# A change to a kernel

A Trainium2 kernel in Tile. Each change is traced through the code before it is run; then its result is given, and at the end why.

## The inputs

From the reference program:

~~~python
D_MODEL = 1024
BATCH = 1
SEQ = 1024
DEPTH = 1
HG_HEADS = 8
HG_DK = 128
HG_DV = D_MODEL // HG_HEADS
HG_KW = HG_HEADS * HG_DK
HG_VW = HG_HEADS * HG_DV
HG_CHUNK = 64
NSA_HEADS = 16
NSA_KV_HEADS = 4
NSA_GROUP = NSA_HEADS // NSA_KV_HEADS
NSA_DIM = 64
NSA_QW = NSA_HEADS * NSA_DIM
NSA_KVW = NSA_KV_HEADS * NSA_DIM
CMP_LEN = 32
CMP_STRIDE = 16
CMP_HIDDEN = 256
SEL_BLOCK = 64
SEL_TOPN = 8
SEL_FORCE = 1000.0
WINDOW = 512
NSA_Q_BLOCK = 32
ROPE_THETA = 10000.0
D_FF = ((8 * D_MODEL + 3 * 256 - 1) // (3 * 256)) * 256
DN_ALPHA = (2.0 * DEPTH) ** 0.25
DN_BETA = (8.0 * DEPTH) ** -0.25
LN_EPS = 1e-5
RMS_EPS = 1e-6
IN_SIZES = (HG_KW, HG_KW, HG_VW, HG_VW,
            NSA_QW, NSA_KVW, NSA_KVW, NSA_KVW, NSA_KVW, NSA_KVW, NSA_KVW,
            3 * NSA_HEADS, D_MODEL, D_MODEL)
IN_SPLITS = tuple(int(v) for v in np.cumsum(IN_SIZES)[:-1])
N_IN = int(sum(IN_SIZES))
kernel_name = 'hybrid_hgrn2_nsa_deepnorm_block'
_first_inputs = setup_inputs
~~~

The reference program's inputs, by name, type and shape:

~~~text
x: float32 [1, 1024, 1024]
positions: int32 [1, 1024]
w_in: float32 [1, 1024, 8752]
hg_lb_logits: float32 [2, 1024]
hg_norm_g: float32 [1, 128]
cmp_k_pos: float32 [1, 32, 64]
cmp_k_w1: float32 [1, 2048, 256]
cmp_k_b1: float32 [1, 256]
cmp_k_w2: float32 [1, 256, 64]
cmp_k_b2: float32 [1, 64]
cmp_v_pos: float32 [1, 32, 64]
cmp_v_w1: float32 [1, 2048, 256]
cmp_v_b1: float32 [1, 256]
cmp_v_w2: float32 [1, 256, 64]
cmp_v_b2: float32 [1, 64]
w_up_hg: float32 [1, 1024, 1024]
w_up_nsa: float32 [1, 1024, 1024]
w_o: float32 [1, 1024, 1024]
ln1_g: float32 [1, 1024]
ln1_b: float32 [1, 1024]
w_ffn_gate: float32 [1, 1024, 2816]
w_ffn_up: float32 [1, 1024, 2816]
w_ffn_down: float32 [1, 2816, 1024]
ln2_g: float32 [1, 1024]
ln2_b: float32 [1, 1024]
~~~

## The kernel

This version passes the check below. Parts that the changes do not touch are left out, as marked.

~~~python
import math
from contextlib import ExitStack, nullcontext
import numpy as np
import concourse.bass as bass
import concourse.tile as tile
from concourse import mybir
F32 = mybir.dt.float32
F32R = mybir.dt.float32r
I32 = mybir.dt.int32
AF = mybir.ActivationFunctionType
OP = mybir.AluOpType
AX = mybir.AxisListType
S = 1024
D = 1024
KT = D // 128
ST = S // 128
KV = 4
G = 4
HD = 64
HH = 8
FF = 2816
FT = FF // 128
ALPHA = 2.0 ** 0.25
NEG = -1e30
LN_EPS = 1e-5
# ... lines 26 to 31 stand in the diff
C_C0 = C_CM + 512
# ... lines 33 to 45 stand in the diff
    c[:, C_CB + 384:C_CB + 512] = tri
    c[:, C_WB:C_WB + 128] = np.where(j > i, np.float32(0), np.float32(NEG))
    c[:, C_WB + 512:C_WB + 640] = tri
    t = np.arange(8)[None, :, None] * 128 + np.arange(128)[:, None, None]
    n = np.arange(64)[None, None, :]
    ok = (16 * n + 31 <= t) & (n < 63)
    c[:, C_CM:C_CM + 512] = np.where(ok, np.float32(0), np.float32(NEG)).reshape(128, 512)
    c[:, C_C0:C_C0 + 64] = ok[:, 0].astype(np.float32)
    cur = t // 64
    k = np.arange(16)[None, None, :]
    forced = (k == 0) | (k == cur) | (k == cur - 1)
    fb = np.where(k <= cur, np.where(forced, np.float32(FORCE), np.float32(0)), np.float32(-1))
# ... lines 58 to 93 stand in the diff
    dbg = dbg or {}
    def copy(eng, o, i):
        if eng == "act":
            nc.scalar.copy(o, i)
        elif eng == "dve":
            nc.vector.tensor_copy(o, i)
        else:
            nc.gpsimd.tensor_copy(o, i)
# ... lines 102 to 104 left out
    def split(hi, lo, src, e1="act", e2="dve"):
        copy(e1, hi, src)
        sub(e2, lo, src, hi.bitcast(F32))
    def dma(o, i):
        o, i = (t.bitcast(F32) if t.dtype == F32R else t for t in (o, i))
        nc.sync.dma_start(o, i)
    def dmo(o, i):
        o, i = (t.bitcast(F32) if t.dtype == F32R else t for t in (o, i))
        nc.sync.dma_start(o, i)
    def mm3(ps, ah, al, bh, bl, start, stop):
        nc.tensor.matmul(ps, ah, bh, start=start, stop=False)
        nc.tensor.matmul(ps, ah, bl, start=False, stop=False)
        nc.tensor.matmul(ps, al, bh, start=False, stop=stop)
# ... lines 118 to 125 stand in the diff
        Rd = dram.tile([2, 2, 64, KV, 512], F32, name="Rd")
        Id = dram.tile([HH, 128, ST, 128], F32, name="Id")
        Gd = dram.tile([2, 8, 128, S], F32, name="Gd")
# ... lines 129 to 187 stand in the diff
            nc.vector.tensor_scalar(kk, kk, magic, None, op0=OP.subtract)
            rest = TWO_PI
# ... lines 190 to 195 left out
            lim = float(np.nextafter(np.float32(math.pi), np.float32(0)))
            nc.vector.tensor_scalar(ang, ang, lim, -lim, op0=OP.min, op1=OP.max)
            nc.scalar.activation(sinT, ang, AF.Sin)
            nc.scalar.activation(kk, ang, AF.Sin, scale=0.5)
# ... lines 200 to 212 stand in the diff
                    nc.vector.tensor_tensor(t[1], pb, sinT[:, sl], op=OP.mult)
                    nc.vector.tensor_tensor(t[2], pb, cosT[:, sl], op=OP.mult)
                    nc.gpsimd.tensor_tensor(t[0], t[0], t[1], op=OP.subtract)
# ... lines 216 to 222 stand in the diff
            def sink_q(kv):
                def f(half, y1, y2):
                    sl = slice(half * 512, half * 512 + 512)
                    for c, y in enumerate(halves(y1, y2)):
                        dmo(Qd[kv, 32 * c:32 * c + 32, :, sl].rearrange("d h s -> h d s"), y)
                return f
            def sink_k(br):
                def f(half, y1, y2):
                    sl = slice(half * 512, half * 512 + 512)
                    for c, y in enumerate(halves(y1, y2)):
                        r0 = 32 * (c % 2)
                        for rep in range(2):
                            dmo(Kd[br, :, c // 2, r0 + 64 * rep:r0 + 64 * rep + 32, sl], y)
                return f
            krt = [a0.tile([128, 2, 8, 64], F32, name=f"krt{j}", tag=f"krt{j}") for j in range(2)]
            def to_blocks(dst, half, src, eng):
                o = dst[:, :, :, half * 32:half * 32 + 32].rearrange("p a r m -> p m r a")
                i = src.rearrange("p (m r a) -> p m r a", r=8, a=2)
                for a in range(2):
                    if eng == "act":
                        nc.scalar.copy(o[:, :, :, a], i[:, :, :, a])
                    else:
                        nc.gpsimd.tensor_copy(o[:, :, :, a], i[:, :, :, a])
# ... lines 246 to 248 left out
            def compress_relay(kind):
                for j in range(2):
                    for a in range(2):
                        if kind == 0:
                            o = Rd[0, a, 32 * j:32 * j + 32].rearrange("d k x -> k d x")
                        else:
                            o = Rd[1, a, :, 2 * j:2 * j + 2].rearrange("d k x -> k d x")
                        dmo(o, krt[j][:, a].rearrange("p r m -> p (r m)"))
            def compress(kind, posT, w1, b1, w2, b2):
# ... lines 258 to 265 left out
                for a in range(2):
# ... lines 267 to 273 left out
                    kh = c0.tile([128, W + 8], F32R, name="kh")
                    kl = c0.tile([128, W + 8], F32R, name="kl")
                    split(kh, kl, kr)
                    def rhs(t, r):
# ... lines 278 to 290 stand in the diff
                                    a == 0 and r4 + r == 0, a == 1 and r4 + r == 7)
                hid = a0.tile([128, 2, KV * 64], F32, name="hid")
                for j in range(2):
                    sg = a0.tile([128, KV * 64], F32, name="sg")
# ... lines 295 to 298 left out
                if kind == 0:
# ... lines 300 to 302 left out
                    pk = ps0.tile([128, KV * 64], F32, name="hps0")
# ... lines 304 to 308 left out
                else:
                    b2r = a0.tile([1, 64], F32, name="b2r")
                    nc.sync.dma_start(b2r, b2.rearrange("d a -> a d"))
                    pv = ps0.tile([64, KV, 64], F32, name="hps0")
                    for kv in range(KV):
# ... lines 314 to 368 stand in the diff
                t = src
                nc.sync.dma_start(dbg[n], t if t.dtype == F32 else t.bitcast(F32))
# ... lines 371 to 384 stand in the diff
        lg = hc.tile([128, 2, HH], F32, name="lg")
        lt = hc.tile([128, 2, HH], F32, name="lt")
        ng = hc.tile([128, 1], F32, name="ng")
        nc.sync.dma_start(lg, lbl)
# ... lines 389 to 394 left out
        nc.vector.reciprocal(lt[:, 1], lt[:, 0])
        nc.vector.tensor_tensor(lb, lg[:, 0], lt[:, 1], op=OP.mult)
# ... lines 397 to 404 stand in the diff
        for j in range(2):
            a = hc.tile([128, 128], F32, name=f"at{j}")
            nc.vector.memset(a, 0.0)
            ats.append(a)
        def hgrn_head(h):
            vi = h1.tile([128, ST, 128], F32, name="vi")
            dma(vi, Id[h])
# ... lines 412 to 425 stand in the diff
                sg = h1.tile([128, 512], F32, name="sg", tag="sg")
                nc.scalar.activation(sg, p, AF.Tanh, scale=0.5)
                T["g", half] = h1.tile([128, 512], F32, name="g", bufs=2)
                nc.vector.scalar_tensor_tensor(T["g", half], sg, 1.0, p, op0=OP.add, op1=OP.mult)
            for half in range(2):
                f = T["f", half]
                nc.vector.tensor_scalar(f, f, lb1[:, h:h + 1], lbm[:, h:h + 1], op0=OP.mult, op1=OP.add)
# ... lines 433 to 439 stand in the diff
                nc.vector.tensor_scalar(f, f, -1.0, 1.0, op0=OP.mult, op1=OP.add)
                nc.vector.tensor_tensor_scan(b, cs[:, C_RS:C_RS + 512], b, 0.0, op0=OP.mult, op1=OP.add)
                eb = h1.tile([128, 512], F32, name="eb")
# ... lines 443 to 452 left out
                p = psp.tile([128, 512], F32, name="pj")
# ... lines 454 to 458 left out
                pot = psp.tile([128, 512], F32, name="pj")
                for pr in range(4):
# ... lines 461 to 463 left out
                    pa, pk, pkv0, pkv1 = (hps[:, 128 * j:128 * j + 128] for j in range(4))
# ... lines 465 to 473 left out
                    for e in range(2):
# ... lines 475 to 480 left out
                        sn = h1.tile([128, 128], F32, name="st", bufs=2)
                        nc.vector.scalar_tensor_tensor(sn, st, eb[:, t0 + 63:t0 + 64], pkv,
                                                       op0=OP.mult, op1=OP.add)
                        st = sn
                nc.scalar.copy(o, pot)
                nc.scalar.activation(o2, pot, AF.Square)
# ... lines 487 to 496 stand in the diff
                for j in range(4):
                    nc.tensor.transpose(p[:, j * 128:j * 128 + 128],
                                        rs[:, half * 4 + j:half * 4 + j + 1].to_broadcast([128, 128]), ident)
                o, g = T["o", half], T["g", half]
                nc.vector.scalar_tensor_tensor(o, o, ng, p, op0=OP.mult, op1=OP.mult)
                nc.gpsimd.tensor_tensor(o, o, g, op=OP.mult)
# ... lines 503 to 509 stand in the diff
                sg = h1.tile([128, 512], F32, name="sgo", tag="sg")
                nc.scalar.activation(sg, p, AF.Tanh, scale=0.5)
                dmo(Gd[which, i, :, half * 512:half * 512 + 512], sg)
        def load_kv(kv):
# ... lines 514 to 525 left out
        def unit(kv, qt, KV_):
            Q = t1.tile([128, G, 128], F32R, name="Q", bufs=2)
            dma(Q, Qd[kv, :, :, qt * 128:qt * 128 + 128])
            gt = lambda br: gates[:, qt, br * 16 + kv * 4:br * 16 + kv * 4 + 4]
            pc = t1.tile([128, G, 64], F32, name="pc", bufs=2)
            for g2 in range(2):
                ps = pss.tile([128, 512], F32, name="sc")
# ... lines 533 to 541 left out
            sm = t1.tile([128, 8, G], F32, name="sm", bufs=2)
# ... lines 543 to 578 left out
            def branch(br):
# ... lines 580 to 593 left out
                mx = t1.tile([128, G, 2], F32, name="mx", bufs=2)
                Ps = []
                for g in range(G):
                    P = t1.tile([128, S if br == 0 else 640], F32, name=f"P{br}", bufs=4)
                    for pi in range(npc):
                        ps = pss.tile([128, 512], F32, name="sc")
# ... lines 600 to 610 left out
                        else:
                            m = bb[:, :w // 64, None].to_broadcast([128, w // 64, 64])
                            po = po.rearrange("p (b s) -> p b s", s=64)
                            pi_ = pi_.rearrange("p (b s) -> p b s", s=64)
# ... lines 615 to 631 stand in the diff
                for g in range(G):
                    nc.tensor.transpose(pt[:n, g * 128:g * 128 + 128], src(g), ident)
                ph = t1.tile([128, 512], F32R, name="ph", bufs=2)
                pl = t1.tile([128, 512], F32R, name="pl", bufs=2)
# ... lines 636 to 638 left out
            pv = psv.tile([128, 512], F32, name="pv")
            Pw, kw0, nw = branch(1)
            Psl, _, ns = branch(0)
# ... lines 642 to 645 left out
            for j in range(ns):
                pv_tile(pv, lambda g: Psl[g][:, j * 128:j * 128 + 128], 128, KV_["v", 0][:, j],
                        False, j == ns - 1)
            ob = t1.tile([64, 512], F32, name="ob")
            nc.scalar.copy(ob, pv[64:128])
# ... lines 651 to 745 stand in the diff
                nc.vector.bn_stats(st6[:, j], y[:, j * 512:j * 512 + 512])
            mv = pool.tile([128, 2], F32, name="mv")
# ... lines 748 to 754 left out
        def out_projection(st, c, cc, W):
            half, j = st // 4, st % 4
            xr = n3.tile([128, 512], F32, name="xr", bufs=3)
            dma(xr, xS[st, :, cc])
            p = ps3.tile([128, 512], F32, name="p3")
# ... lines 760 to 763 left out
        def first_norm(st):
            half, j = st // 4, st % 4
            if j == 0:
                hT.append((mt if half else accp).tile([128, 2, KT, 512], F32R, name="mt"))
# ... lines 768 to 774 stand in the diff
                    k = c * 4 + q
                    nc.tensor.transpose(p[:, q * 128:q * 128 + 128], hn[:, k * 128:k * 128 + 128], ident)
# ... lines 777 to 800 stand in the diff
            return
        w4 = p2.enter_context(tc.tile_pool(name="w4", bufs=2))
        n4 = p2.enter_context(tc.tile_pool(name="n4", bufs=1))
        psg = p2.enter_context(tc.tile_pool(name="psg", bufs=2, space=bass.MemoryType.PSUM))
# ... lines 805 to 807 left out
        for f0 in range(0, FT, GS):
            fs = range(f0, min(f0 + GS, FT))
            act, wd = {}, {}
            for f in fs:
# ... lines 812 to 815 left out
                    h = w4.tile([128, KT, 128], F32R, name="wh", bufs=3)
                    l = w4.tile([128, KT, 128], F32R, name="wl", bufs=3)
# ... lines 818 to 824 left out
                for half in range(2):
                    pg = psg.tile([128, 512], F32, name="pg")
                    pu = psg.tile([128, 512], F32, name="pu")
# ... lines 828 to 841 left out
            for st in range(ST):
                ss = slice(st * 128, st * 128 + 128)
                for c in range(2):
                    cc = slice(c * 512, c * 512 + 512)
# ... lines 846 to 855 left out
def arrange(i):
# ... lines 857 to 860 left out
    def tiles(m, n):
        r, c = m.shape
        return f(m.reshape(r // 128, 128, c // n, n).transpose(2, 1, 0, 3))
    def pos_t(p):
        return f(p.reshape(2, 8, 2, 64).transpose(2, 3, 0, 1).reshape(128, 16))
    a = dict(
# ... lines 867 to 880 stand in the diff
        a[p + "b1"] = f(g(f"cmp_{p}_b1")[0].reshape(2, 128).T)
        w2 = g(f"cmp_{p}_w2")[0].reshape(2, 128, 64).transpose(1, 0, 2)
        a[p + "w2"] = f(np.concatenate([w2, w2], 2))
        a[p + "b2"] = f(g(f"cmp_{p}_b2").reshape(64, 1))
    a["wuh"] = tiles(g("w_up_hg")[0], 128)
    a["wun"] = tiles(g("w_up_nsa")[0], 128)
    a["wo"] = tiles(g("w_o")[0], 512)
    a["ln1"] = f(np.concatenate([g("ln1_g"), g("ln1_b")], 1))
    a["wfg"] = tiles(g("w_ffn_gate")[0], 128)
    a["wfu"] = tiles(g("w_ffn_up")[0], 128)
# ... lines 891 to 897 stand in the diff
    from concourse.bass_utils import run_bass_kernel_spmd
    arr = arrange(inputs)
    nc = bacc.Bacc("TRN2", target_bir_lowering=False, num_devices=1)
    arrays, args = {}, []
    for n in NAMES:
        arrays[f"in_{n}_dram"] = arr[n]
        args.append(nc.dram_tensor(f"in_{n}_dram", arr[n].shape, mybir.dt.from_np(arr[n].dtype),
                                   kind="ExternalInput").ap())
    args.append(nc.dram_tensor("out_0_dram", (1, S, D), F32, kind="ExternalOutput").ap())
# ... lines 907 to 910 left out
~~~

## The check

Each version is built for the chip and then run in the instruction-level simulator with its race detector on. The run must end, and the outputs must be finite and agree with the reference within bounds. A version can fail by a data race, a semaphore race, a deadlock, NaN or inf, wrong values, a read of memory that it has not written, or a refusal by the build. The simulator fills memory that was never written with NaN and refuses most reads of bytes that still belong to an earlier tile. Tile gives a tile its slot at its first write; tiles of one tag take their slots in the order in which the code first writes them, while other ready work may be reordered; a deadlock over slots is found when the kernel is built. The race detector takes semaphore waits and drains, with what follows from them, as order. Queue order serves between TensorE's matmuls and transposes, except in the row-tile case below; on another engine it does not order a compute instruction's write after an earlier compute instruction's read, whatever the distance. It also counts as data races, when nothing orders them, two engines on one PSUM bank and 32-partition quadrant, reads included; two matmuls from different row tiles of one tiling mode into one bank and quadrant; and two Pool instructions in which different Q7 cores both read or both write the same 16 partitions, the cores being counted from each operand's start partition. A wait on an engine's compute instruction covers its earlier compute instructions. Most reads of SBUF or PSUM bytes last written under another tensor's name are refused, padding included.

## Change 1, to the kernel above

~~~diff
--- before.py
+++ after.py
@@ -26,6 +26,7 @@
 RMS_EPS = 1e-6
 FORCE = 1000.0
 TWO_PI = 2.0 * math.pi
+A_ID, A_ON, A_IF, A_N = 0, 128, 192, 193
 C_CB = 0
 C_WB = C_CB + 512
 C_CM = C_WB + 640
@@ -33,13 +34,13 @@
 C_FB = C_C0 + 64
 C_RS = C_FB + 128
 C_HM = C_RS + 512
-C_ON = C_HM + 128
-C_IF = C_ON + 128
-C_N = C_IF + 2
-def constant_table():
-    full = np.zeros((128, 128 + C_N), np.float32)
-    full[:, :128] = np.eye(128, dtype=np.float32)
-    c = full[:, 128:]
+C_N = C_HM + 128
+def constant_tables():
+    a = np.zeros((128, A_N), np.float32)
+    a[:, :128] = np.eye(128, dtype=np.float32)
+    a[:, A_ON:A_ON + 64] = 1.0
+    a[:, A_IF] = np.tile((10000.0 ** (-np.arange(32) / 32)).astype(np.float32), 4)
+    c = np.zeros((128, C_N), np.float32)
     i = np.arange(128)[:, None]
     j = np.arange(128)[None, :]
     tri = np.where(j > i, np.float32(NEG), np.float32(0))
@@ -58,36 +59,33 @@
     c[:, C_FB:C_FB + 128] = fb.reshape(128, 128)
     c[:, C_RS:C_RS + 512] = (np.arange(512) % 64 != 0).astype(np.float32)
     c[:, C_HM:C_HM + 128] = ((i // 64 == j // 64) & (i <= j)).astype(np.float32)
-    c[:, C_ON:C_ON + 128] = 1.0
-    half = 32
-    inv = (10000.0 ** (-np.arange(half) / half)).astype(np.float32)
-    c[:, C_IF] = np.tile(inv, 4)
-    c[:, C_IF + 1] = RMS_EPS
-    return full
+    return a, c
 def rope_columns(width):
     c = np.arange(width).reshape(-1, 4, 2, 32)
     return c.transpose(0, 2, 1, 3).reshape(-1)
 OFF = dict(zip(
     ["hq", "hf", "hi", "hg", "nq", "kc", "vc", "ks", "vs", "kw", "vw", "ng", "ga", "gb"],
     np.cumsum([0, 1024, 1024, 1024, 1024, 1024, 256, 256, 256, 256, 256, 256, 48, 1024])))
-CHUNKS = {}
-def chunk_columns():
-    cols = []
+def column_order():
+    r = rope_columns(256)
+    pairs, names = [], []
     def add(name, idx):
-        idx = np.asarray(idx).reshape(-1, 128)
-        CHUNKS[name] = (len(cols), len(idx))
-        cols.extend(idx)
-    r = rope_columns(256)
+        for n, c in enumerate(np.asarray(idx).reshape(-1, 256)):
+            pairs.append(c)
+            names.append((name, n))
+    add("vc", OFF["vc"] + np.arange(256))
     add("kc", OFF["kc"] + r)
-    add("vc", OFF["vc"] + np.arange(256))
     add("ks", OFF["ks"] + r)
     add("kw", OFF["kw"] + r)
     add("nq", OFF["nq"] + rope_columns(1024))
-    for n in ("hq", "hf", "hg", "ga", "gb"):
-        add(n, OFF[n] + np.arange(1024))
-    return np.concatenate(cols)
-CHUNK_COLS = chunk_columns()
-def body(tc, xT, xS, pos, cst, wT, wV, wI, wG, lbl, normg, kpos, kw1, kb1, kw2, kb2, vpos, vw1, vb1,
+    add("vs", OFF["vs"] + np.arange(256))
+    add("vw", OFF["vw"] + np.arange(256))
+    add("hi", OFF["hi"] + np.arange(1024))
+    singles = np.concatenate([OFF[n] + np.arange(1024) for n in ("hq", "hf", "hg", "ga", "gb")])
+    return np.concatenate(pairs), {k: n for n, k in enumerate(names)}, singles
+PAIR_COLS, PAIRS, SINGLE_COLS = column_order()
+SINGLES = {n: 8 * j for j, n in enumerate(("hq", "hf", "hg", "ga", "gb"))}
+def body(tc, xT, xS, pos, csa, csb, wA, wB, wG, lbl, normg, kpos, kw1, kb1, kw2, kb2, vpos, vw1, vb1,
          vw2, vb2, wuh, wun, wo, ln1, wfg, wfu, wfd, ln2, out, dbg=None):
     nc = tc.nc
     ctx = ExitStack()
@@ -118,8 +116,11 @@
     with ctx:
         const = ctx.enter_context(tc.tile_pool(name="const", bufs=1))
         dram = ctx.enter_context(tc.tile_pool(name="dram", bufs=1, space=bass.MemoryType.DRAM))
-        ident = const.tile([128, 128], F32, name="ident")
-        nc.sync.dma_start(ident, cst[:, :128])
+        ca = const.tile([128, A_N], F32, name="ca")
+        nc.sync.dma_start(ca, csa)
+        ident = ca[:, A_ID:A_ID + 128]
+        powc = const.tile([128, 1], F32, name="powc")
+        nc.vector.memset(powc, -0.5)
         Qd = dram.tile([KV, 128, G, S], F32, name="Qd")
         Kd = dram.tile([2, KV, 2, 128, S], F32, name="Kd")
         Vd = dram.tile([8, 128, ST, 128], F32, name="Vd")
@@ -129,59 +130,64 @@
         Md = dram.tile([8, 128, S], F32, name="Md")
         Ad = dram.tile([8, 128, S], F32, name="Ad")
         Bd = dram.tile([KV, G, HD, S], F32, name="Bd")
-        px = ExitStack()
-        kc_ = px.enter_context(tc.tile_pool(name="kc_", bufs=1))
-        cs = kc_.tile([128, C_N], F32, name="cs")
-        nc.sync.dma_start(cs, cst[:, 128:])
-        xp = px.enter_context(tc.tile_pool(name="xp", bufs=1))
-        wp = px.enter_context(tc.tile_pool(name="wp", bufs=2))
-        xh = xp.tile([128, KT, S], F32R, name="xh")
-        xl = xp.tile([128, KT, S], F32R, name="xl")
-        def weights(src, n, tag=""):
-            w = wp.tile([128, KT, n], F32, name="w" + tag)
-            dma(w, src)
-            h = wp.tile([128, KT, n], F32R, name="wh" + tag)
-            l = wp.tile([128, KT, n], F32R, name="wl" + tag)
-            split(h, l, w)
-            return h, l
-        def proj_T(ps, w, half):
-            h, l = w
-            sl = slice(half * 512, half * 512 + 512)
-            for k in range(KT):
-                mm3(ps, h[:, k], l[:, k], xh[:, k, sl], xl[:, k, sl], k == 0, k == KT - 1)
-        def chunk(name, i):
-            base, n = CHUNKS[name]
-            assert i < n
-            return weights(wT[base + i], 128)
+        pk = ExitStack()
+        kc_ = pk.enter_context(tc.tile_pool(name="kc_", bufs=1))
         gates = kc_.tile([128, ST, 48], F32, name="gates")
         KC = kc_.tile([128, 2, KV * 64], F32R, name="KC")
         VC = kc_.tile([64, KV, 128], F32R, name="VC")
+        px = ExitStack()
+        xp = px.enter_context(tc.tile_pool(name="xp", bufs=1, side="right"))
+        xh = xp.tile([128, KT, S], F32R, name="xh")
+        xl = xp.tile([128, KT, S], F32R, name="xl")
+        def chunk(pool, src, n, e1="act", e2="dve"):
+            w = pool.tile([128, KT, n], F32, name="w")
+            dma(w, src)
+            h = pool.tile([128, KT, n], F32R, name="wh")
+            l = pool.tile([128, KT, n], F32R, name="wl")
+            split(h, l, w, e1, e2)
+            return h, l
+        def proj_T(ps, w, half, c0=0):
+            h, l = w
+            sl = slice(half * 512, half * 512 + 512)
+            cc = slice(c0, c0 + 128)
+            for k in range(KT):
+                mm3(ps, h[:, k, cc], l[:, k, cc], xh[:, k, sl], xl[:, k, sl], k == 0, k == KT - 1)
         p0 = ExitStack()
         with p0:
+            wpa = p0.enter_context(tc.tile_pool(name="wpa", bufs=2, side="right"))
             a0 = p0.enter_context(tc.tile_pool(name="a0", bufs=1))
             a2 = p0.enter_context(tc.tile_pool(name="a2", bufs=2))
             ps0 = p0.enter_context(tc.tile_pool(name="ps0", bufs=1, space=bass.MemoryType.PSUM))
+            def pair(name, i=0):
+                return chunk(wpa, wA[PAIRS[name, i]], 256)
+            w_first = pair("vc")
+            cosT = a0.tile([128, S], F32, name="cosT")
+            sinT = a0.tile([128, S], F32, name="sinT")
+            pt = a0.tile([128, S], I32, name="pt", tag="krt0")
+            dma(pt, pos.to_broadcast([128, S]))
+            x0x = ExitStack()
+            x0 = x0x.enter_context(tc.tile_pool(name="x0", bufs=1))
+            xr = []
+            for k in range(0, KT, 2):
+                r = x0.tile([128, 2, S], F32, name=f"xr{k}")
+                dma(r, xT[:, k:k + 2])
+                xr += [r[:, 0], r[:, 1]]
             wg = a0.tile([128, KT, 48], F32, name="wg")
-            nc.scalar.dma_start(wg, wG)
+            dma(wg, wG)
             gp = ps0.tile([128, ST, 48], F32, name="gp")
             for k in range(KT):
-                xr = a2.tile([128, S], F32, name="xr", tag="xr")
-                dma(xr, xT[:, k])
-                split(xh[:, k], xl[:, k], xr)
+                split(xh[:, k], xl[:, k], xr[k], "act", "pool" if k % 4 == 3 else "dve")
                 for st in range(ST):
-                    nc.tensor.matmul(gp[:, st], xr[:, st * 128:st * 128 + 128], wg[:, k],
+                    nc.tensor.matmul(gp[:, st], xr[k][:, st * 128:st * 128 + 128], wg[:, k],
                                      start=(k == 0 and st == 0), stop=(k == KT - 1),
                                      skip_group_check=True)
             nc.scalar.activation(gates, gp, AF.Tanh, scale=0.5)
             nc.vector.tensor_scalar(gates, gates, 0.5, 0.5, op0=OP.mult, op1=OP.add)
-            cosT = a0.tile([128, S], F32, name="cosT")
-            sinT = a0.tile([128, S], F32, name="sinT")
-            pt = a0.tile([128, S], I32, name="pt", tag="krt0")
-            nc.sync.dma_start(pt, pos.to_broadcast([128, S]))
+            x0x.close()
             ang = a0.tile([128, S], F32, name="ang", tag="krt1")
-            kk = a2.tile([128, S], F32, name="kk", tag="xr")
+            kk = a0.tile([128, S], F32, name="kk")
             nc.vector.tensor_copy(ang, pt)
-            nc.vector.tensor_scalar(ang, ang, cs[:, C_IF:C_IF + 1], None, op0=OP.mult)
+            nc.vector.tensor_scalar(ang, ang, ca[:, A_IF:A_IF + 1], None, op0=OP.mult)
             magic = 1.5 * 2.0 ** 23
             nc.vector.tensor_scalar(kk, ang, 1.0 / TWO_PI, None, op0=OP.mult)
             nc.vector.tensor_scalar(kk, kk, magic, None, op0=OP.add)
@@ -200,13 +206,13 @@
             nc.vector.tensor_tensor(kk, kk, kk, op=OP.mult)
             nc.vector.tensor_scalar(cosT, kk, -2.0, 1.0, op0=OP.mult, op1=OP.add)
             def rope(name, i, sink):
-                A, B = chunk(name, 2 * i), chunk(name, 2 * i + 1)
+                w = pair(name, i)
                 for half in range(2):
                     sl = slice(half * 512, half * 512 + 512)
                     pa = ps0.tile([128, 512], F32, name="pa", bufs=2)
                     pb = ps0.tile([128, 512], F32, name="pb", bufs=2)
-                    proj_T(pa, A, half)
-                    proj_T(pb, B, half)
+                    proj_T(pa, w, half)
+                    proj_T(pb, w, half, 128)
                     t = [a2.tile([128, 512], F32, name=f"rt{j}") for j in range(4)]
                     nc.vector.tensor_tensor(t[0], pa, cosT[:, sl], op=OP.mult)
                     nc.vector.tensor_tensor(t[3], pa, sinT[:, sl], op=OP.mult)
@@ -216,7 +222,7 @@
                     nc.gpsimd.tensor_tensor(t[2], t[2], t[3], op=OP.add)
                     sink(half, t[0], t[2])
             def halves(y1, y2):
-                r = [a2.tile([128, 512], F32R, name=f"rh{j}") for j in range(4)]
+                r = [a2.tile([128, 512], F32R, name=f"rh{j}", bufs=1) for j in range(4)]
                 split(r[0], r[2], y1)
                 split(r[1], r[3], y2)
                 return r
@@ -278,13 +284,13 @@
                         o = r * 64 + a
                         return bass.AP(tensor=t.tensor, offset=t.offset + o,
                                        ap=[t.ap[0], [512, KV], [1, 64]])
-                    for r4 in range(0, 8, 4):
-                        w1r = c0.tile([128, 4, 256], F32, name="w1r")
-                        nc.sync.dma_start(w1r, w1[:, 8 * a + r4:8 * a + r4 + 4])
-                        w1h = c0.tile([128, 4, 256], F32R, name="w1h")
-                        w1l = c0.tile([128, 4, 256], F32R, name="w1l")
+                    for r4 in range(0, 8, 2):
+                        w1r = c0.tile([128, 2, 256], F32, name="w1r")
+                        nc.sync.dma_start(w1r, w1[:, 8 * a + r4:8 * a + r4 + 2])
+                        w1h = c0.tile([128, 2, 256], F32R, name="w1h")
+                        w1l = c0.tile([128, 2, 256], F32R, name="w1l")
                         split(w1h, w1l, w1r)
-                        for r in range(4):
+                        for r in range(2):
                             for j in range(2):
                                 js = slice(j * 128, j * 128 + 128)
                                 mm3(hps[j], w1h[:, r, js], w1l[:, r, js], rhs(kh, r4 + r), rhs(kl, r4 + r),
@@ -314,55 +320,54 @@
                         for j in range(2):
                             nc.tensor.matmul(pv[:, kv], hid[:, j, kv * 64:kv * 64 + 64],
                                              w2s[:, j, :64], start=j == 0, stop=False)
-                        nc.tensor.matmul(pv[:, kv], cs[0:1, C_ON:C_ON + 64], b2r,
+                        nc.tensor.matmul(pv[:, kv], ca[0:1, A_ON:A_ON + 64], b2r,
                                          start=False, stop=True)
                     vf = a0.tile([64, KV, 64], F32, name="vcf")
                     nc.scalar.copy(vf, pv)
                     split(VC[:, :, :64], VC[:, :, 64:], vf)
-            c0x = ExitStack()
-            c0 = c0x.enter_context(tc.tile_pool(name="c0", bufs=1))
+            c0 = p0.enter_context(tc.tile_pool(name="c0", bufs=1))
+            for half in range(2):
+                for j, nm in ((0, "pa"), (1, "pb")):
+                    pa = ps0.tile([128, 512], F32, name=nm, bufs=2)
+                    proj_T(pa, w_first, half, 128 * j)
+                    to_blocks(krt[j], half, pa, "act")
+            compress_relay(1)
             rope("kc", 0, sink_c)
             compress_relay(0)
-            for j in range(2):
-                w = chunk("vc", j)
-                for half in range(2):
-                    pa = ps0.tile([128, 512], F32, name="pa", bufs=2)
-                    proj_T(pa, w, half)
-                    to_blocks(krt[j], half, pa, "act")
-            compress_relay(1)
+            compress(1, vpos, vw1, vb1, vw2, vb2)
             rope("kw", 0, sink_k(1))
             compress(0, kpos, kw1, kb1, kw2, kb2)
             rope("ks", 0, sink_k(0))
-            compress(1, vpos, vw1, vb1, vw2, vb2)
-            def proj_S(w, st, pst):
-                h, l = w
-                sl = slice(st * 128, st * 128 + 128)
-                for k in range(KT):
-                    mm3(pst, xh[:, k, sl], xl[:, k, sl], h[:, k], l[:, k], k == 0, k == KT - 1)
-            c0x.close()
-            v0 = p0.enter_context(tc.tile_pool(name="v0", bufs=1))
-            for part in range(3):
-                src = wV if part == 0 else wI[part - 1]
-                wv = v0.tile([128, KT, 512], F32R, name="wvh")
-                wvl = v0.tile([128, KT, 512], F32R, name="wvl")
-                for k in range(KT):
-                    wr = v0.tile([128, 512], F32, name="wvr")
-                    dma(wr, src[:, k])
-                    split(wv[:, k], wvl[:, k], wr)
-                for st in range(ST):
-                    pst = ps0.tile([128, 512], F32, name="pa" if st % 2 else "pb", bufs=2)
-                    proj_S((wv, wvl), st, pst)
-                    if part == 0:
-                        vt = v0.tile([128, 8, 128], F32R, name="vt", tag="vt")
-                        split(vt[:, :, :64], vt[:, :, 64:], pst.rearrange("p (c d) -> p c d", d=64))
-                        dmo(Vd[:, :, st].rearrange("c p d -> p c d"), vt)
-                    else:
-                        it = v0.tile([128, 512], F32, name="it", tag="vt")
-                        copy("act", it, pst)
-                        dmo(Id[4 * (part - 1):4 * part, :, st].rearrange("c p d -> p c d"),
-                            it.rearrange("p (c d) -> p c d", d=128))
+            def values(name, i, evacuate):
+                h, l = pair(name, i)
+                for s2 in range(0, ST, 2):
+                    p = ps0.tile([128, 2, 256], F32, name="pa" if s2 % 4 else "pb", bufs=2)
+                    for j in range(2):
+                        sl = slice((s2 + j) * 128, (s2 + j) * 128 + 128)
+                        for k in range(KT):
+                            mm3(p[:, j], xh[:, k, sl], xl[:, k, sl], h[:, k], l[:, k], k == 0, k == KT - 1)
+                    evacuate(s2, p)
+            def sink_v(br):
+                def f(s2, p):
+                    vt = a2.tile([128, KV, 2, 128], F32R, name="vt", tag="vt", bufs=1)
+                    p_ = p.rearrange("p t (c d) -> p c t d", d=64)
+                    split(vt[:, :, :, :64], vt[:, :, :, 64:], p_)
+                    dmo(Vd[4 * br:4 * br + 4, :, s2:s2 + 2].rearrange("c p t d -> p c (t d)"),
+                        vt.rearrange("p c t d -> p c (t d)"))
+                return f
+            def sink_i(i):
+                def f(s2, p):
+                    it = a2.tile([128, 2, 2, 128], F32, name="it", tag="vt", bufs=1)
+                    copy("act", it, p.rearrange("p t (c d) -> p c t d", d=128))
+                    dmo(Id[2 * i:2 * i + 2, :, s2:s2 + 2].rearrange("c p t d -> p c (t d)"),
+                        it.rearrange("p c t d -> p c (t d)"))
+                return f
+            for br, n in enumerate(("vs", "vw")):
+                values(n, 0, sink_v(br))
             for kv in range(KV):
                 rope("nq", kv, sink_q(kv))
+            for i in range(4):
+                values("hi", i, sink_i(i))
         if "a0" in dbg:
             for n, src in (("gates", gates), ("KC", KC), ("VC", VC), ("Qd", Qd), ("Kd", Kd), ("Vd", Vd),
                            ("Id", Id)):
@@ -371,14 +376,19 @@
             px.close()
             return
         p1 = ExitStack()
-        hc = p1.enter_context(tc.tile_pool(name="hc", bufs=1))
-        h1 = p1.enter_context(tc.tile_pool(name="h1", bufs=1))
         t1 = p1.enter_context(tc.tile_pool(name="t1", bufs=1))
+        cs = t1.tile([128, C_N], F32, name="cs")
+        dma(cs, csb)
         psp = p1.enter_context(tc.tile_pool(name="psp", bufs=2, space=bass.MemoryType.PSUM))
         pss = p1.enter_context(tc.tile_pool(name="pss", bufs=2, space=bass.MemoryType.PSUM))
         pst = p1.enter_context(tc.tile_pool(name="pst", bufs=2, space=bass.MemoryType.PSUM))
         psv = p1.enter_context(tc.tile_pool(name="psv", bufs=1, space=bass.MemoryType.PSUM))
         psh = p1.enter_context(tc.tile_pool(name="psh", bufs=1, space=bass.MemoryType.PSUM))
+        p1h = ExitStack()
+        h1 = hc = p1h.enter_context(tc.tile_pool(name="h1", bufs=1))
+        wpb = px.enter_context(tc.tile_pool(name="wpb", bufs=2, side="right"))
+        def single(name, i):
+            return chunk(wpb, wB[SINGLES[name] + i], 128, "act", "pool")
         lb = hc.tile([128, HH], F32, name="lb")
         lb1 = hc.tile([128, HH], F32, name="lb1")
         lbm = hc.tile([128, HH], F32, name="lbm")
@@ -397,8 +407,6 @@
         nc.vector.tensor_scalar(lb1, lb, -0.5, 0.5, op0=OP.mult, op1=OP.add)
         nc.vector.tensor_tensor(lbm, lb, lb1, op=OP.add)
         nc.vector.tensor_scalar(ng, ng, 0.5, None, op0=OP.mult)
-        powh = hc.tile([128, 1], F32, name="powh")
-        nc.vector.memset(powh, -0.5)
         hmi = hc.tile([128, 128], I32, name="hmi")
         nc.vector.tensor_copy(hmi, cs[:, C_HM:C_HM + 128])
         ats = []
@@ -412,14 +420,14 @@
             st = h1.tile([128, 128], F32, name="st", bufs=2)
             nc.vector.memset(st, 0.0)
             T = {}
-            Wf = chunk("hf", h)
+            Wf = single("hf", h)
             for half in range(2):
                 p = psp.tile([128, 512], F32, name="pj")
                 proj_T(p, Wf, half)
                 T["f", half] = h1.tile([128, 512], F32, name="f", tag="f", bufs=3)
                 nc.scalar.activation(T["f", half], p, AF.Tanh, scale=0.5)
             yield
-            Wg = chunk("hg", h)
+            Wg = single("hg", h)
             for half in range(2):
                 p = psp.tile([128, 512], F32, name="pj")
                 proj_T(p, Wg, half)
@@ -433,7 +441,7 @@
                 b = T["b", half] = h1.tile([128, 512], F32, name="b", bufs=2)
                 nc.scalar.activation(b, f, AF.Ln)
             yield
-            Wq = chunk("hq", h)
+            Wq = single("hq", h)
             rs = h1.tile([128, 8], F32, name="rs")
             for half in range(2):
                 f, b = T["f", half], T["b", half]
@@ -487,10 +495,10 @@
                 hps = psh.tile([128, 512], F32, name="hps")
                 for j in range(4):
                     nc.tensor.matmul(hps[:, j:j + 1], o2[:, j * 128:j * 128 + 128],
-                                     cs[:, C_ON:C_ON + 1], start=True, stop=True, skip_group_check=True)
+                                     ca[:, A_ON:A_ON + 1], start=True, stop=True, skip_group_check=True)
                 r4 = rs[:, half * 4:half * 4 + 4]
                 nc.vector.tensor_scalar(r4, hps[:, :4], 1.0 / 128, RMS_EPS, op0=OP.mult, op1=OP.add)
-                nc.gpsimd.tensor_tensor(r4, r4, powh.to_broadcast([128, 4]), op=OP.pow)
+                nc.gpsimd.tensor_tensor(r4, r4, powc.to_broadcast([128, 4]), op=OP.pow)
                 yield
             for half in range(2):
                 p = psp.tile([128, 512], F32, name="pj")
@@ -503,7 +511,7 @@
                 dmo(Ad[h, :, half * 512:half * 512 + 512], o)
             yield
         def mixing_gate(which, i):
-            w = chunk("ga" if which == 0 else "gb", i)
+            w = single("ga" if which == 0 else "gb", i)
             for half in range(2):
                 p = psp.tile([128, 512], F32, name="pj")
                 proj_T(p, w, half)
@@ -615,17 +623,24 @@
                         nc.vector.tensor_tensor_reduce(po, pi_, m, 1.0, 3.0 * NEG, op0=OP.add, op1=OP.max,
                                                        accum_out=mx[:, g, pi:pi + 1])
                     if npc == 2:
-                        nc.vector.tensor_tensor(mx[:, g, 0:1], mx[:, g, 0:1], mx[:, g, 1:2], op=OP.max)
-                    nc.vector.tensor_scalar(mx[:, g, 1:2], mx[:, g, 0:1], -0.125, None, op0=OP.mult)
-                    den = sm[:, 2 + 2 * br, g:g + 1]
+                        nc.vector.tensor_scalar(mx[:, g, 1:2], mx[:, g, 0:1], mx[:, g, 1:2], -0.125,
+                                                op0=OP.max, op1=OP.mult)
+                    else:
+                        nc.vector.tensor_scalar(mx[:, g, 1:2], mx[:, g, 0:1], -0.125, None, op0=OP.mult)
+                    den = sm[:, 2 + 2 * br]
                     nc.scalar.activation(P[:, :nk], P[:, :nk], AF.Exp, scale=0.125, bias=mx[:, g, 1:2],
-                                         accum_out=den)
-                    c = sm[:, 3 + 2 * br, g:g + 1]
-                    nc.vector.tensor_scalar(c, den, 1e-30, None, op0=OP.max)
-                    nc.vector.reciprocal(c, c)
-                    nc.vector.tensor_tensor(c, c, gt(1 + br)[:, g:g + 1], op=OP.mult)
-                    nc.gpsimd.tensor_tensor(P[:, :nk], P[:, :nk], c.to_broadcast([128, nk]), op=OP.mult)
+                                         accum_out=den[:, g:g + 1])
                     Ps.append(P)
+                c = sm[:, 3 + 2 * br]
+                nc.vector.tensor_scalar(c, den, 1e-30, None, op0=OP.max)
+                nc.vector.reciprocal(c, c)
+                nc.vector.tensor_tensor(c, c, gt(1 + br), op=OP.mult)
+                for g in range(G):
+                    P, cg = Ps[g], c[:, g:g + 1]
+                    if g == G - 1:
+                        nc.scalar.activation(P[:, :nk], P[:, :nk], AF.Copy, scale=cg)
+                    else:
+                        nc.gpsimd.tensor_tensor(P[:, :nk], P[:, :nk], cg.to_broadcast([128, nk]), op=OP.mult)
                 return Ps, k0 // 128, nk // 128
             def pv_tile(pv, src, n, lhs, first, last):
                 pt = pst.tile([128, 512], F32, name="pt")
@@ -651,95 +666,108 @@
             nc.vector.tensor_tensor(ob, pv[0:64], ob, op=OP.add)
             dmo(Bd[kv, :, :, qt * 128:qt * 128 + 128].rearrange("g d s -> d g s"),
                 ob.rearrange("p (g s) -> p g s", g=G))
-        heads = [hgrn_head(h) for h in range(HH)]
         def filler():
             for h in range(HH):
-                yield from hgrn_head(h)
-                mixing_gate(0, h)
-                yield
-                mixing_gate(1, h)
-                yield
+                for _ in hgrn_head(h):
+                    yield 14.0
+                for which in range(2):
+                    mixing_gate(which, h)
+                    yield 10.4
+            p1h.close()
+            px.close()
+            begin_up()
+            for m in range(KT):
+                up_a(m)
+                yield 10.4
+        def tiles_of(qt):
+            return qt + 1 + min(qt + 1, 5)
+        U = {}
+        pu = ExitStack()
+        def begin_up():
+            U["ab"] = pu.enter_context(tc.tile_pool(name="ab", bufs=8, side="right"))
+            U["wq"] = pu.enter_context(tc.tile_pool(name="wq", bufs=2, side="right"))
+            U["sg"] = pu.enter_context(tc.tile_pool(name="sg_", bufs=2, side="right"))
+            U["a"] = [load_split(Ad[k]) for k in range(KT)]
+        def load_split(src):
+            r = U["sg"].tile([128, S], F32, name="abr")
+            dma(r, src)
+            h = U["ab"].tile([128, S], F32R, name="abh")
+            l = U["ab"].tile([128, S], F32R, name="abl")
+            split(h, l, r, "act", "pool")
+            return h, l
+        def up(pool, name, w, A, half):
+            p = pool.tile([128, 512], F32, name=name)
+            sl = slice(half * 512, half * 512 + 512)
+            for k in range(KT):
+                h, l = A[k]
+                mm3(p, w[0][:, k], w[1][:, k], h[:, sl], l[:, sl], k == 0, k == KT - 1)
+            return p
+        def up_a(m):
+            w = chunk(U["wq"], wuh[m], 128, "act", "pool")
+            for half in range(2):
+                sl = slice(half * 512, half * 512 + 512)
+                gt_ = U["sg"].tile([128, 512], F32, name="gt")
+                dma(gt_, Gd[0, m, :, sl])
+                p = up(psp, "pj", w, U["a"], half)
+                t = U["sg"].tile([128, 512], F32, name="mg")
+                nc.vector.scalar_tensor_tensor(t, gt_, 1.0, p, op0=OP.add, op1=OP.mult)
+                dmo(Md[m, :, sl], t)
         fill = filler()
-        units = [(kv, qt) for kv in range(KV) for qt in range(ST)]
+        units = [(kv, qt) for kv in range(KV) for qt in (7, 0, 6, 1, 5, 2, 4, 3)]
         KV_ = None
-        steps = HH * 7
-        done = 0
+        total_u = sum(tiles_of(qt) + 3 for _, qt in units)
+        total_f = HH * (5 * 14.0 + 2 * 10.4) + KT * 10.4
+        du = df = 0.0
+        last_kv = -1
         for n, (kv, qt) in enumerate(units):
-            if qt == 0:
+            if kv != last_kv:
                 KV_ = load_kv(kv)
+                last_kv = kv
             unit(kv, qt, KV_)
-            while done * len(units) < steps * (n + 1):
-                next(fill, None)
-                done += 1
+            du += tiles_of(qt) + 3
+            while df * total_u < total_f * du:
+                v = next(fill, None)
+                if v is None:
+                    break
+                df += v
         for _ in fill:
             pass
         p1.close()
-        px.close()
+        pk.close()
         if "a1" in dbg:
             for n, src in (("Ad", Ad), ("Bd", Bd), ("Gd", Gd)):
                 nc.sync.dma_start(dbg[n], src)
             return
         p2 = ExitStack()
         mt = p2.enter_context(tc.tile_pool(name="mt", bufs=1))
-        pr_ = ExitStack()
-        mtb = pr_.enter_context(tc.tile_pool(name="mtb", bufs=1, side="right"))
-        p2a = ExitStack()
-        ab = p2a.enter_context(tc.tile_pool(name="ab", bufs=1))
-        wq = p2a.enter_context(tc.tile_pool(name="wq", bufs=2))
-        sg_ = p2a.enter_context(tc.tile_pool(name="sg_", bufs=2))
-        ps2 = p2a.enter_context(tc.tile_pool(name="ps2", bufs=4, space=bass.MemoryType.PSUM))
-        def load_split(src, nm):
-            h = ab.tile([128, KT, S], F32R, name="abh")
-            l = ab.tile([128, KT, S], F32R, name="abl")
-            for k in range(KT):
-                r = sg_.tile([128, S], F32, name="abr")
-                dma(r, src(k))
-                split(h[:, k], l[:, k], r)
-            return h, l
-        def weights2(src):
-            w = wq.tile([128, KT, 128], F32, name="w")
-            dma(w, src)
-            h = wq.tile([128, KT, 128], F32R, name="wh")
-            l = wq.tile([128, KT, 128], F32R, name="wl")
-            split(h, l, w)
-            return h, l
+        p3 = ExitStack()
+        mtb = p3.enter_context(tc.tile_pool(name="mtb", bufs=1))
+        w3 = p3.enter_context(tc.tile_pool(name="w3", bufs=1))
+        ps3 = p3.enter_context(tc.tile_pool(name="ps3", bufs=2, space=bass.MemoryType.PSUM))
+        ps2x = ExitStack()
+        ps2 = ps2x.enter_context(tc.tile_pool(name="ps2", bufs=4, space=bass.MemoryType.PSUM))
         mh = [p.tile([128, 2, KT, 512], F32R, name="mt") for p in (mt, mtb)]
         Bf = Bd.rearrange("k g d s -> (k g d) s")
-        for which in range(2):
-            ah, al = load_split((lambda k: Ad[k]) if which == 0 else
-                                (lambda k: Bf[k * 128:k * 128 + 128]), "ab")
-            for m in range(KT):
-                wh_, wl_ = weights2((wuh if which == 0 else wun)[m])
-                gt_ = sg_.tile([128, S], F32, name="gt")
-                dma(gt_, Gd[which, m])
-                for half in range(2):
-                    sl = slice(half * 512, half * 512 + 512)
-                    p = ps2.tile([128, 512], F32, name="p2")
-                    for k in range(KT):
-                        mm3(p, wh_[:, k], wl_[:, k], ah[:, k, sl], al[:, k, sl], k == 0, k == KT - 1)
-                    if which == 0:
-                        t = sg_.tile([128, 512], F32, name="mg")
-                        nc.vector.scalar_tensor_tensor(t, gt_[:, sl], 1.0, p, op0=OP.add, op1=OP.mult)
-                        dmo(Md[m, :, sl], t)
-                    else:
-                        t = sg_.tile([128, 512], F32, name="mg")
-                        m1 = sg_.tile([128, 512], F32, name="m1")
-                        dma(m1, Md[m, :, sl])
-                        nc.vector.scalar_tensor_tensor(t, gt_[:, sl], 1.0, p, op0=OP.add, op1=OP.mult)
-                        nc.gpsimd.tensor_tensor(t, t, m1, op=OP.add)
-                        nc.scalar.activation(mh[half][:, 0, m], t, AF.Copy, scale=0.5)
-                        nc.vector.scalar_tensor_tensor(mh[half][:, 1, m], t, 0.5,
-                                                       mh[half][:, 0, m].bitcast(F32),
-                                                       op0=OP.mult, op1=OP.subtract)
-        p2a.close()
-        accp = p2.enter_context(tc.tile_pool(name="accp", bufs=1))
+        U["b"] = [load_split(Bf[k * 128:k * 128 + 128]) for k in range(KT)]
+        for m in range(KT):
+            w = chunk(U["wq"], wun[m], 128)
+            for half in range(2):
+                sl = slice(half * 512, half * 512 + 512)
+                gt_ = U["sg"].tile([128, 512], F32, name="gt")
+                dma(gt_, Gd[1, m, :, sl])
+                m1 = U["sg"].tile([128, 512], F32, name="m1", bufs=1)
+                dma(m1, Md[m, :, sl])
+                p = up(ps2, "p2", w, U["b"], half)
+                t = U["sg"].tile([128, 512], F32, name="mg")
+                nc.vector.scalar_tensor_tensor(t, gt_, 1.0, p, op0=OP.add, op1=OP.mult)
+                nc.gpsimd.tensor_tensor(t, t, m1, op=OP.add)
+                nc.scalar.activation(mh[half][:, 0, m], t, AF.Copy, scale=0.5)
+                nc.vector.scalar_tensor_tensor(mh[half][:, 1, m], t, 0.5, mh[half][:, 0, m].bitcast(F32),
+                                               op0=OP.mult, op1=OP.subtract)
+        pu.close()
+        accp = p2.enter_context(tc.tile_pool(name="accp", bufs=1, side="right"))
         acc = accp.tile([128, ST, D], F32, name="acc")
-        p3 = ExitStack()
-        w3 = p3.enter_context(tc.tile_pool(name="w3", bufs=1))
-        n3 = p3.enter_context(tc.tile_pool(name="n3", bufs=2))
-        ps3 = p3.enter_context(tc.tile_pool(name="ps3", bufs=2, space=bass.MemoryType.PSUM))
-        powc = accp.tile([128, 1], F32, name="powc")
-        nc.vector.memset(powc, -0.5)
+        n3 = p3.enter_context(tc.tile_pool(name="n3", bufs=2, side="right"))
         def norm(y, gb, o, pool, eng):
             st6 = pool.tile([128, 2, 6], F32, name="st6")
             for j in range(2):
@@ -768,7 +796,7 @@
             y = acc[:, st]
             hn = n3.tile([128, D], F32, name="hn")
             norm(y, g1, hn, n3, None)
-            nc.gpsimd.tensor_scalar(y, hn, ALPHA, None, op0=OP.mult)
+            nc.scalar.activation(y, hn, AF.Copy, scale=ALPHA)
             for c in range(2):
                 p = ps3.tile([128, 512], F32, name="pt3")
                 for q in range(4):
@@ -777,24 +805,24 @@
                 t = hT[half][:, :, c * 4:c * 4 + 4, j * 128:j * 128 + 128]
                 p_ = p.rearrange("p (k s) -> p k s", k=4)
                 split(t[:, 0], t[:, 1], p_)
-        g1 = w3.tile([128, 2 * D], F32, name="g1")
+        g1 = n3.tile([128, 2 * D], F32, name="g1", bufs=1)
         dma(g1, ln1.to_broadcast([128, 2 * D]))
         hT = []
         for c in range(2):
             cc = slice(c * 512, c * 512 + 512)
             W = []
             for k in range(KT):
-                r = n3.tile([128, 512], F32, name="wor", bufs=3)
+                r = w3.tile([128, 512], F32, name="wor", bufs=2)
                 dma(r, wo[c, :, k])
-                w = w3.tile([128, 2, 512], F32R, name="wo", bufs=10)
+                w = w3.tile([128, 2, 512], F32R, name="wo", bufs=8)
                 split(w[:, 0], w[:, 1], r)
                 W.append(w)
             for st in range(ST):
                 out_projection(st, c, cc, W)
                 if c:
                     first_norm(st)
+        ps2x.close()
         p3.close()
-        pr_.close()
         if "a3" in dbg:
             nc.sync.dma_start(dbg["acc"], acc)
             p2.close()
@@ -867,14 +895,13 @@
         xT=f(x.T.reshape(KT, 128, S).transpose(1, 0, 2)),
         xS=f(x.reshape(ST, 128, D)),
         pos=f(g("positions").reshape(1, S)),
-        cst=constant_table(),
-        wT=tiles(w[:, CHUNK_COLS], 128),
-        wV=tiles(np.concatenate([w[:, OFF[n]:OFF[n] + 256] for n in ("vs", "vw")], 1), 512)[0],
-        wI=tiles(w[:, OFF["hi"]:OFF["hi"] + 1024], 512),
+        wA=tiles(w[:, PAIR_COLS], 256),
+        wB=tiles(w[:, SINGLE_COLS], 128),
         wG=tiles(w[:, OFF["ng"]:OFF["ng"] + 48], 48)[0],
         lbl=f(g("hg_lb_logits").reshape(2, HH, 128).transpose(2, 0, 1)),
         normg=f(g("hg_norm_g").reshape(128, 1)),
     )
+    a["csa"], a["csb"] = constant_tables()
     for p in ("k", "v"):
         a[p + "pos"] = pos_t(g(f"cmp_{p}_pos")[0])
         a[p + "w1"] = f(g(f"cmp_{p}_w1")[0].reshape(16, 128, 256).transpose(1, 0, 2))
@@ -891,7 +918,7 @@
     a["wfd"] = f(g("w_ffn_down")[0].reshape(FT, 128, D))
     a["ln2"] = f(np.concatenate([g("ln2_g"), g("ln2_b")], 1))
     return a
-NAMES = ["xT", "xS", "pos", "cst", "wT", "wV", "wI", "wG", "lbl", "normg", "kpos", "kw1", "kb1", "kw2",
+NAMES = ["xT", "xS", "pos", "csa", "csb", "wA", "wB", "wG", "lbl", "normg", "kpos", "kw1", "kb1", "kw2",
          "kb2", "vpos", "vw1", "vb1", "vw2", "vb2", "wuh", "wun", "wo", "ln1", "wfg", "wfu", "wfd", "ln2"]
 def kernel(**inputs):
     import concourse.bacc as bacc
~~~

### Trace

1. Hunks in order.
- Constants split into `csa` [128,193] (identity, 64 ones, frequencies) and `csb` [128,2496].
- Weights regrouped into 256-column pairs `wA` and 128-column singles `wB`.
- `ca`, `powc` in `const`; `xp`, `wpa` on the right; `x0` holds all of x; `kk` gets its own tag.
- `rope` uses one pair; `rh` bufs=1; `w1r/h/l` halved.
- `vc` projected first; `values`, `sink_v`, `sink_i` write `Vd`, `Id`.
- `cs` moves to `t1`; `h1` closes early; `wpb` splits on Pool.
- Softmax tail batched over g; the last g scales on ScalarE.
- Filler gains `up_a`; new qt order.
- Phase 2 pools rearranged; `wo` bufs=8; `ps2` and `ps3` open together.

2. Do the columns match? `tiles(w[:, PAIR_COLS], 256)` gives [n,128,8,256]. Pair i holds the old chunks 2i and 2i+1, read as `cc` 0:128 and 128:256. For `vc`, `128 * j` feeds `krt[j]`, the old `chunk("vc", j)`. `SINGLES` gives hq 0, hf 8, hg 16, ga 24, gb 32, the order of `singles`. `ca[0:1, 128:192]` and `ca[:, 128:129]` fall inside `a[:, A_ON:A_ON + 64] = 1.0`; column 192 is the frequency. All agree.

3. `values`: s2 = 0, 2, 4, 6 use tags pb, pa, pb, pa. [128,2,256] fp32 is 2 KiB, one bank. The Trainium skill, "PSUM — Partial Sum Buffer", states that a first matmul clears the written-bits of the bank but not the data. Group j=0 ends at k=7 before j=1 starts, so its sums survive. `vt` is p c t d with hi in `:64` and lo in `64:`, so all 128 columns are written before the DMA. `Vd[4*br:4*br+4]` puts vs at 0–3 and vw at 4–7, the old concatenation order. `(t d)` merges because t steps 128 in both `Vd` and `vt`. `Id[2i:2i+2]` for i=3 is heads 6, 7. The ScalarE copy and the VectorE subtract read one bank, but the subtract also reads `hi`, which orders it after the copy.

4. Slots in phase 0. `pt` (tag krt0) is read only by `tensor_copy(ang, pt)`; `ang` (krt1) is last read by the two Sin activations. Neither depends on `to_blocks`, so `krt[0]`, `krt[1]` receive their slots. `w_first` holds one of two `wh`/`wl` slots until four `proj_T` calls end; `kc` takes the second, `kw` follows after the release. `compress_relay(1)` reads `krt` before `sink_c` rewrites it, a dependency on the same tile that Tile tracks. `compress(1)` comes after `compress_relay(1)`, `compress(0)` after `compress_relay(0)`. No cycle appears.

5. SBUF in phase 0, bytes per partition, while `x0` is open: const 800+32; `kc_` 1536+2048+2048 = 5632; `xp` 65536; `wpa` 3×8192×2 = 49152; `a2` rt 16384 + rh 8192 + vt 4096 = 28672; `x0` 32768; printed `a0` tiles 5×4096 + 1536 + 2048 + 1024 + 256 + 1024 = 26368. Sum 208960. The Trainium skill, "SBUF — State Buffer", gives about 208 KiB usable, 212992 bytes. That leaves about 3,900 for `a0` tiles in omitted lines, such as `w2s`; those lines are left out. With `c0` in place of `x0`: `rhs` reaches 3×512+7×64+1+63 = 2048, so rows near 2056 elements, 3×8224 + 3×2048 = 30816, below the `x0` figure. The printed tiles fit.

6. Phase 1 space. `cs` shrinks by 130 columns and `wpb` equals the old `wp` at 24 KiB. After `p1h.close()` and `px.close()`, 88 KiB plus `h1` is freed; `ab` 64, `wq` 24 and `sg_` 8+4+4+2 = 18 KiB arrive. Printed `h1` tiles already exceed 18 KiB (vi 4, f 6, g 4, b 4, sg 2, eb 2), so the peak does not rise.

7. Phase 2 space: 832 + `mt` 32768 + `mtb` 32768 + `w3` (4096+32768) + `pu` 108544 = 211776, which is about 1,000 under about 212,800. After `pu.close()`: `accp` 64 KiB and `n3` about 22 KiB replace 106 KiB. PSUM: `ps3` tags p3, pt3 ×2 = 4 banks, `ps2` 4 banks, 8 in all, exactly the supply; the phase-1 PSUM pools were closed by `p1.close()`.

8. Are the closings nested? Left: `h1` above `t1` above `kc_`, closed in that order. Right: `wpb` then `xp` by `px.close()`, then the `pu` pools, then `accp`, `n3`, with `n3` closing in `p3.close()` first. `ps2x.close()` precedes `p3.close()`. `powc` lives in `const`, so `norm` still finds it. Each side unwinds last-in first-out.

9. Filler. Five printed yields per head match `5 * 14.0`; any remainder drains in `for _ in fill` before `p1.close()`, so `up_a` uses `psp` while open. `begin_up` runs after head 7 has written `Ad[7]` and `Gd[0,7]`. `abh`, `abl` have 8 slots for k = 0..7. `U["b"]` needs those 8 back; their last reader is `up_a(7)`, which needs nothing from phase 2. `Md[m]` is written in `up_a` before `dma(m1, Md[m, :, sl])`. `wo` bufs=8 holds one c; c=1 waits for the eight projections of c=0, which need `mh`, `xr`, `p3`, `acc` and the c=0 `wo` tiles, none of the c=1 ones. Each slot wait resolves.

10. Unit order 7,0,6,1,5,2,4,3. `load_kv` now triggers on `kv != last_kv`, so at n = 0, 8, 16, 24. Printed unit code takes qt as an index only and writes a disjoint `Bd` slice; parts of `unit` are left out.

11. Softmax. `tensor_scalar(mx1, mx0, mx1, -0.125, max, mult)` gives −0.125·max, the old two steps, with one fp32 pointer scalar and one immediate on [128,1]. `den` columns 0..3 are all written by `accum_out` before `c` reads them. Four `P` tiles were already live in `Ps` with bufs=4. `c` = gate/den per column is applied per g. The Trainium skill, "ScalarE: Activation LUTs", allows scale as a per-partition pointer, which covers `scale=cg`.

12. New Pool work. `"pool"` subtracts take `xr`, `w` or `r`, all SBUF, starting at partition 0, so each core keeps its own 16 partitions. The PSUM-sourced `split` in `sink_v` keeps act/dve. The body of `sub` is left out, and on a float32r output from Pool the Trainium skill does not say.

13. Weighing. No fault certain on every schedule was found. What stays open is refusal at build: about 3,900 bytes for unseen `a0` tiles, about 1,000 bytes spare in phase 2, and the Pool float32r write. The riskiest new access is `U["b"]` reusing all eight `abh`/`abl` slots, closed by `for _ in fill: pass`, which traces every `up_a` reader first. The version is expected to pass, with a space refusal the next most likely result.

Verdict before the run: it passes the check (chance of passing: 60 in 100).

### Result

The version passed the check.

## Why change 1 passed

A near version was refused by the build:

~~~text
ValueError: Not enough space for pool "c0" with 36.09375 kb per partition, max_allocated=0 in MemoryType.SB. There was 33.65625 kb per partition left
  Pool allocated at kernel.py:328
  line 935, in kernel: body(tc, *args)
  line 116, in body: with ctx:
~~~

From that version to this one:

~~~diff
--- before.py
+++ after.py
@@ -285,11 +285,11 @@
                         return bass.AP(tensor=t.tensor, offset=t.offset + o,
                                        ap=[t.ap[0], [512, KV], [1, 64]])
-                    for r4 in range(0, 8, 4):
-                        w1r = c0.tile([128, 4, 256], F32, name="w1r")
-                        nc.sync.dma_start(w1r, w1[:, 8 * a + r4:8 * a + r4 + 4])
-                        w1h = c0.tile([128, 4, 256], F32R, name="w1h")
-                        w1l = c0.tile([128, 4, 256], F32R, name="w1l")
+                    for r4 in range(0, 8, 2):
+                        w1r = c0.tile([128, 2, 256], F32, name="w1r")
+                        nc.sync.dma_start(w1r, w1[:, 8 * a + r4:8 * a + r4 + 2])
+                        w1h = c0.tile([128, 2, 256], F32R, name="w1h")
+                        w1l = c0.tile([128, 2, 256], F32R, name="w1l")
                         split(w1h, w1l, w1r)
-                        for r in range(4):
+                        for r in range(2):
                             for j in range(2):
                                 js = slice(j * 128, j * 128 + 128)
@@ -744,7 +744,7 @@
         mtb = p3.enter_context(tc.tile_pool(name="mtb", bufs=1))
         w3 = p3.enter_context(tc.tile_pool(name="w3", bufs=1))
+        ps3 = p3.enter_context(tc.tile_pool(name="ps3", bufs=2, space=bass.MemoryType.PSUM))
         ps2x = ExitStack()
         ps2 = ps2x.enter_context(tc.tile_pool(name="ps2", bufs=4, space=bass.MemoryType.PSUM))
-        ps3 = p3.enter_context(tc.tile_pool(name="ps3", bufs=2, space=bass.MemoryType.PSUM))
         mh = [p.tile([128, 2, KT, 512], F32R, name="mt") for p in (mt, mtb)]
         Bf = Bd.rearrange("k g d s -> (k g d) s")
@@ -756,5 +756,5 @@
                 gt_ = U["sg"].tile([128, 512], F32, name="gt")
                 dma(gt_, Gd[1, m, :, sl])
-                m1 = U["sg"].tile([128, 512], F32, name="m1")
+                m1 = U["sg"].tile([128, 512], F32, name="m1", bufs=1)
                 dma(m1, Md[m, :, sl])
                 p = up(ps2, "p2", w, U["b"], half)
~~~

The place that the message names is SBUF in phase 0. The change keeps `xp` (64 KiB) and the new `wpa` (three tags × 8 KiB × 2 = 48 KiB) open while `c0` is allocated, and `c0` now lives until `p0` ends. The rule comes from the build message: a pool must fit in what is left per partition when it opens.

The near version kept `w1r = c0.tile([128, 4, 256], F32, name="w1r")`, with `w1h` and `w1l` alike: 3 × 4 KiB = 12 KiB. Its `c0` asked for 36.09375 KiB with 33.65625 KiB left, 2.4375 KiB short. This version writes `[128, 2, 256]` and `range(0, 8, 2)`: 3 × 2 KiB = 6 KiB. So `c0` needs 30.09375 KiB = 30816 bytes, leaving 3648 of 34464. The other two hunks, the order of `ps3` and `bufs=1` on `m1`, touch only pools opened after phase 0 and do not change the space left for `c0`.

The passing kernel also had the four-row tiles. It had room because `wp` held 128-column chunks, 24 KiB against the 48 KiB of `wpa`, a growth that outweighs `cs` leaving phase 0 (about 10 KiB) and the net 8 KiB saved in `a2` and `a0`.

The sums keep their order: `r4 + r` still runs 0 to 7, and `start` and `stop` still test `r4 + r == 0` and `r4 + r == 7`. The simulator pass settles nothing about the chip (not run).

The trace in hindsight. Step 5 decided it: its `c0` figure of 30816 bytes equals the message's 36.09375 KiB less 6 KiB. It inferred the third 8224-byte row and `W` from left-out lines, and it did not note that the four-row tiles would overflow. The message leaves 34464 bytes, against 36800 from the printed tiles under the 212992 estimate, so about 2336 bytes lie in unprinted tiles or reserve. `x0` at 32768 bytes then has about 1696 spare. Steps 6, 7, 9, 10 and 12 also rested on left-out lines. The result settles the unseen `a0` tiles, the narrow phase-2 fit, and that the build accepts the `"pool"` split into float32r.

To carry over. When a change widens a pool that stays open across a phase, as `wpa` does here, add up in bytes every pool live at the opening of each later pool in that phase, including tiles whose shapes shrank in the same diff.
